# A change to a kernel

A Trainium2 kernel in Tile. Each change is traced through the code before it is run; then its result is given, and at the end why.

## The inputs

From the reference program:

~~~python
D_MODEL = 1024
BATCH = 1
SEQ = 512
DEPTH = 2
N_MIXERS = 2
D_PLE = 256
D_FF = 2816
RMS_EPS = 1e-6
SSD_EXPAND = 2
SSD_D_INNER = SSD_EXPAND * D_MODEL
SSD_HEAD_DIM = 64
SSD_HEADS = SSD_D_INNER // SSD_HEAD_DIM
SSD_GROUPS = 8
SSD_D_STATE = 128
SSD_CONV = 5
SSD_CHUNK = 128
SSD_BC = SSD_GROUPS * SSD_D_STATE
SSD_CONV_DIM = SSD_D_INNER + 4 * SSD_BC
SSD_IN_DIM = SSD_D_INNER + SSD_CONV_DIM + 2 * SSD_HEADS
GRID_W = 64
NA_HEAD_DIM = 64
NA_HEADS = D_MODEL // NA_HEAD_DIM
NA_WIN_ROWS = 8
NA_WIN_COLS = 16
NA_QBLOCK_COLS = 16
NA_KBLOCK_COLS = NA_QBLOCK_COLS + NA_WIN_COLS
NA_RPB_ROWS = 2 * NA_WIN_ROWS - 1
NA_RPB_COLS = 2 * NA_WIN_COLS - 1
N_SSD_LAYERS = (DEPTH + 1) // 2
N_NA_LAYERS = DEPTH // 2
kernel_name = "bidir_hybrid_ssd_natten_macaron"
~~~

The reference program's inputs, by name, type and shape:

~~~text
x: float32 [1, 512, 1024]
p: float32 [2, 1, 512, 256]
ffn1_norm: float32 [2, 1024]
ffn1_w_gu: float32 [2, 1024, 5632]
ffn1_w_down: float32 [2, 2816, 1024]
mix_norm: float32 [2, 1024]
ffn2_norm: float32 [2, 1024]
ffn2_w_gu: float32 [2, 1024, 5632]
ffn2_w_down: float32 [2, 2816, 1024]
ple_norm: float32 [2, 1024]
ple_w_gate: float32 [2, 1024, 1024]
ple_w_proj: float32 [2, 256, 1024]
ple_post_norm: float32 [2, 1024]
ssd_w_in: float32 [1, 1024, 8256]
ssd_conv_w: float32 [1, 5, 6144]
ssd_conv_b: float32 [1, 6144]
ssd_dt_bias: float32 [1, 2, 32]
ssd_a_log: float32 [1, 2, 32]
ssd_d: float32 [1, 32]
ssd_norm: float32 [1, 2048]
ssd_w_out: float32 [1, 2048, 1024]
na_w_qkv: float32 [1, 1024, 3072]
na_q_norm: float32 [1, 64]
na_k_norm: float32 [1, 64]
na_rpb: float32 [1, 16, 15, 31]
na_w_out: float32 [1, 1024, 1024]
~~~

## The kernel

This version passes the check below. Parts that the changes do not touch are left out, as marked.

~~~python
from contextlib import ExitStack
import concourse.bass as bass
import concourse.tile as tile
from concourse import mybir
from concourse._compat import with_exitstack
F32 = mybir.dt.float32
F32R = mybir.dt.float32r
I32 = mybir.dt.int32
AF = mybir.ActivationFunctionType
ALU = mybir.AluOpType
AX = mybir.AxisListType
P = 128
T = 512
D = 1024
KD = D // P
DEPTH = 2
FF = 2816
NF = FF // P
CHUNKS = ((0, 8), (8, 15), (15, 22))
EPS = 1e-6
NH = 32
NG = 8
NC = T // P
NEG = -1.0e30
SCRATCH = 1024
FILL = 12288 - 10016
C_G1, C_GM, C_G2, C_GP, C_GQ = 0, 16, 32, 48, 64
C_SN = 80
C_D = 96
C_CW = 112
C_CB = 352
C_DTB, C_NQ, C_NK = 400, 401, 402
C_N = 403
M_LE, M_GE, M_GT, M_LT, M_ID, M_BLK, M_SEL = 0, 128, 256, 384, 512, 640, 768
M_N = 896
KC0 = (0, 8, 24, 32)
VAR = (0, 1, 1, 2)
@with_exitstack
def trunk(ctx, tc, A, out):
    nc = tc.nc
    v, s, g, te, sy = nc.vector, nc.scalar, nc.gpsimd, nc.tensor, nc.sync
    cp = ctx.enter_context(tc.tile_pool(name="cp", bufs=1))
    sp = ctx.enter_context(tc.tile_pool(name="sp", bufs=12))
    fp = ctx.enter_context(tc.tile_pool(name="fp", bufs=1))
    v.memset(fp.tile([P, FILL // 4], F32, name="fill")[:, :1], 0.0)
    wp = ctx.enter_context(tc.tile_pool(name="wp", bufs=4))
    bp = ctx.enter_context(tc.tile_pool(name="bp", bufs=1))
    ps = ctx.enter_context(tc.tile_pool(name="ps", bufs=2, space=bass.MemoryType.PSUM))
    dp = ctx.enter_context(tc.tile_pool(name="dp", bufs=1, space=bass.MemoryType.DRAM))
    uid = [0]
    def nm(t):
        uid[0] += 1
        return f"{t}{uid[0]}"
    def sm(shape, dt=F32):
        return sp.tile([P] + list(shape), dt, name=nm("sm"), tag="sm", bufs=12)
    def slot(tag, bufs):
        return lambda: bp.tile([P, T], F32, name=nm(tag), tag=tag, bufs=bufs)
    hs, t2, sc, sq = slot("hs", 8), slot("t2", 7), slot("sc", 15), slot("sq", 4)
    def md(dt=F32):
        return bp.tile([P, 2, T], dt, name=nm("md"), tag="md", bufs=24)
    def xa(dt=F32R):
        return md(dt)
    def rt():
        return bp.tile([P, T], F32, name=nm("rt"), tag="rt", bufs=3)
    def bank(tag, bufs):
        return ps.tile([P, T], F32, name=nm("ps"), tag=tag, bufs=bufs)
    mm_bank = lambda: bank("mm", 5)
    px_bank = lambda: bank("px", 3)
    cst = cp.tile([P, C_N], F32, name="cst")
    h = [hs() for _ in range(KD)]
    msk = cp.tile([P, M_N], F32, name="msk")
    ones_d = cp.tile([P, P], F32, name="ones_d")
    v.memset(ones_d, 1.0 / D)
    warm = cp.tile([P, 1], F32, name="warm")
    ident = msk[:, M_ID:M_ID + P]
    def col(i):
        return cst[:, i:i + 1]
    def park(k):
        hd = dp.tile([P, T], F32, name=nm("hd"))
        sy.dma_start(out=hd, in_=h[k])
        h[k] = None
        return hd
    def fetch(k, hd):
        h[k] = hs()
        sy.dma_start(out=h[k], in_=hd)
    stop = A.get("stage", 4 * DEPTH)
    def plan():
        for i in range(stop):
            l, w = divmod(i, 4)
            if w in (0, 2):
                gu, dn = (A["w_gu1"][l], A["w_dn1"][l]) if w == 0 else (A["w_gu2"][l], A["w_dn2"][l])
                for c, (a, b) in enumerate(CHUNKS):
                    for f in range(a, b):
                        yield gu[f, 0]
                        yield gu[f, 1]
                    for a, b in CHUNKS[max(c - 1, 0):c] + CHUNKS[-1:] * (c == len(CHUNKS) - 1):
                        if w == 2 and b == NF:
                            for n in range(2):
                                yield A["w_proj"][l, n]
                        for d in range(KD):
                            yield dn[d, :, a * P:b * P]
            elif w == 3:
                for n in range(KD):
                    yield A["w_gate"][l, n]
            elif l % 2 == 0:
                for n in range(65):
                    yield A["w_in"][n]
                for x in range(2):
                    for d in range(KD):
                        yield A["w_out"][d, :, x * 1024:(x + 1) * 1024]
            else:
                for n in range(24):
                    yield A["w_qkv"][n]
                for d in range(KD):
                    yield A["w_ao"][d]
    todo, raws, ready = plan(), [], []
    def load_unit():
        src = next(todo, None)
        if src is not None:
            raw = wp.tile([P, 1024], F32, name=nm("wr"), tag="wr", bufs=4)
            n = src.shape[-1]
            sy.dma_start(out=raw[:, :n], in_=src)
            raws.append((raw, n))
    def split_unit():
        load_unit()
        if raws:
            raw, n = raws.pop(0)
            hi = wp.tile([P, 1024], F32R, name=nm("wh"), tag="wh", bufs=3)
            s.copy(out=hi[:, :n], in_=raw[:, :n])
            lo = wp.tile([P, 1024], F32R, name=nm("wl"), tag="wl", bufs=3)
            v.tensor_sub(out=lo[:, :n], in0=raw[:, :n], in1=hi[:, :n])
            ready.append((hi, lo))
    def unit():
        while len(ready) < 3 and (raws or not ready):
            split_unit()
        return ready.pop(0)
    def gemm(pt, w, pairs, first=True, last=True, off=0, cols=slice(0, T)):
        hi, lo = w
        n = len(pairs)
        for k, xp in enumerate(pairs):
            sl = slice((off + k) * P, (off + k + 1) * P)
            te.matmul(out=pt, lhsT=hi[:, sl], rhs=xp[:, 0, cols], start=first and k == 0, stop=False)
            te.matmul(out=pt, lhsT=hi[:, sl], rhs=xp[:, 1, cols], start=False, stop=False)
            te.matmul(out=pt, lhsT=lo[:, sl], rhs=xp[:, 0, cols], start=False, stop=last and k == n - 1)
    def split(dst, src, gain):
        if gain is None:
            cast = s.copy(out=dst[:, 0, :], in_=src)
            v.tensor_sub(out=dst[:, 1, :], in0=src, in1=dst[:, 0, :])
        else:
            cast = s.activation(out=dst[:, 0, :], in_=src, func=AF.Copy, scale=gain)
            v.scalar_tensor_tensor(out=dst[:, 1, :], in0=src, scalar=gain, in1=dst[:, 0, :],
                                   op0=ALU.mult, op1=ALU.subtract)
        return cast
    def newton_rsqrt(m, y, a):
        v.tensor_scalar(out=y.bitcast(I32), in0=m.bitcast(I32), scalar1=1, scalar2=None, op0=ALU.arith_shift_right)
        v.tensor_scalar(out=y.bitcast(I32), in0=y.bitcast(I32), scalar1=-1, scalar2=0x5F3759DF,
                        op0=ALU.mult, op1=ALU.add)
        for _ in range(3):
            v.tensor_mul(out=a, in0=y, in1=y)
            v.scalar_tensor_tensor(out=a, in0=a, scalar=-0.5, in1=m, op0=ALU.mult, op1=ALU.mult)
            v.scalar_tensor_tensor(out=y, in0=a, scalar=1.5, in1=y, op0=ALU.add, op1=ALU.mult)
    class SumSq:
        def __init__(self):
            self.acc = None
        def add(self, src, fast=False):
            q = sq()
            s.activation(out=q, in_=src, func=AF.Square)
            if self.acc is None:
                self.acc = q
            else:
                (v if fast else g).tensor_add(out=self.acc, in0=self.acc, in1=q)
        def rsqrt(self, scale=1.0, eps=EPS):
            pt = px_bank()
            te.matmul(out=pt, lhsT=ones_d, rhs=self.acc, start=True, stop=True)
            m, a, y = sc(), sc(), rt()
            v.tensor_scalar(out=m, in0=pt, scalar1=scale, scalar2=eps, op0=ALU.mult, op1=ALU.add)
            newton_rsqrt(m, y, a)
            return y
        def begin(self, scale=1.0, eps=EPS):
            pt = px_bank()
            for c in range(NC):
                te.matmul(out=pt[:, c:c + 1], lhsT=self.acc[:, c * P:(c + 1) * P], rhs=ones_d[:, :1],
                          start=True, stop=True)
            m, a, self.y = sm([NC]), sm([NC]), sm([NC])
            v.tensor_scalar(out=m, in0=pt[:, :NC], scalar1=scale, scalar2=eps, op0=ALU.mult, op1=ALU.add)
            newton_rsqrt(m, self.y, a)
        def end(self):
            pt = px_bank()
            for c in range(NC):
                te.matmul(out=pt[:, c * P:(c + 1) * P], lhsT=self.y[:, c:c + 1].to_broadcast([P, P]), rhs=ident,
                          start=True, stop=True)
            r = rt()
            s.copy(out=r, in_=pt)
            return r
    class Norm:
        def __init__(self, gain, alloc=xa):
            self.gain = gain
            self.alloc = alloc
            self.ss = SumSq()
            self.pairs = []
        def prep(self, k, count=True):
            pr = self.alloc()
            self.last_cast = split(pr, h[k], col(self.gain + k))
            self.pairs.append(pr)
            if count:
                self.count(k)
        def count(self, k):
            self.ss.add(h[k], fast=k == KD - 1)
        def factor(self):
            return self.ss.rsqrt()
        def begin(self, half=False):
            if half:
                self.ss.begin(4.0, 4.0 * EPS)
            else:
                self.ss.begin()
        def end(self):
            return self.ss.end()
    def ffn(norm, nxt, between=lambda: None, first=None):
        R = [None]
        mids = {}
        held = []
        def gate_up(f):
            pg, pu = mm_bank(), mm_bank()
            if first and f == 0:
                first(pg, pu, norm.pairs)
                held.append((f, pg, pu))
                return
            gemm(pg, unit(), norm.pairs)
            gemm(pu, unit(), norm.pairs)
            if R[0] is None:
                R[0] = norm.factor()
            held.append((f, pg, pu))
            while held:
                activate(*held.pop(0))
        def activate(f, pg, pu):
            gm = t2()
            v.tensor_mul(out=gm, in0=pg, in1=R[0])
            sg = sc()
            s.activation(out=sg, in_=gm, func=AF.Silu)
            um = t2()
            v.tensor_mul(out=um, in0=pu, in1=R[0])
            g.tensor_mul(out=um, in0=um, in1=sg)
            m = md(F32R)
            split(m, um, None)
            mids[f] = m
        def down(c, finish=None):
            a, b = CHUNKS[c]
            for d in range(KD):
                pt = mm_bank()
                gemm(pt, unit(), [mids[f] for f in range(a, b)])
                v.scalar_tensor_tensor(out=h[d], in0=pt, scalar=0.5, in1=h[d], op0=ALU.mult, op1=ALU.add)
                if c == len(CHUNKS) - 1:
                    nxt(d)
                if d == 2 and finish is not None:
                    finish()
        for c in range(len(CHUNKS)):
            for f in range(*CHUNKS[c]):
                gate_up(f)
            if c:
                down(c - 1)
        made = between()
        if made is None:
            down(len(CHUNKS) - 1)
            return
        down(len(CHUNKS) - 1, made[1])
        return made[0]
    def ple_proj(l):
        pt_ = xa(F32)
        sy.dma_start(out=pt_, in_=A["p"][l])
        prs = []
        for k in range(2):
            pr = xa()
            split(pr, pt_[:, k, :], None)
            prs.append(pr)
        ss = SumSq()
# ... lines 276 to 288 left out
        def finish():
            r3 = ss.rsqrt(4.0, 4.0 * EPS)
            for n in range(KD):
                v.scalar_tensor_tensor(out=pp[n], in0=pp[n], scalar=col(C_GQ + 8 * l + n), in1=r3,
                                       op0=ALU.mult, op1=ALU.mult)
        return pp, finish
    def ple(l, norm, pp, nxt):
        halves = (slice(0, T // 2), slice(T // 2, T))
        def gate(n, pt, R, cs):
            u = t2()[:, cs]
            v.tensor_mul(out=u, in0=pt, in1=R[:, cs])
            s.activation(out=u, in_=u, func=AF.Tanh)
            v.scalar_tensor_tensor(out=u, in0=u, scalar=1.0, in1=pp[n][:, cs], op0=ALU.add, op1=ALU.mult)
            v.tensor_add(out=h[n][:, cs], in0=h[n][:, cs], in1=u)
        R = None
        for n in range(KD):
# ... lines 305 to 318 left out
            if n == 1:
                R = norm.end()
# ... lines 321 to 325 left out
    def ssd(norm, nxt):
        ccw = cp.tile([P, 288], F32, name="ccw")
        v.tensor_scalar(out=ccw, in0=cst[:, C_CW:C_CW + 288], scalar1=0.5, scalar2=None, op0=ALU.mult)
        ea = cp.tile([P, 64], F32, name="ea")
        sy.dma_start(out=ea, in_=A["alog"].to_broadcast([P, 64]))
        tc.keep_in_program_order(s.activation(out=ea, in_=ea, func=AF.Exp))
        ones_t = cp.tile([P, P], F32, name="ones_t")
        v.memset(ones_t, 1.0)
        hk = list(h)
        hd = [park(k) for k in range(KD)]
# ... lines 336 to 340 left out
        R = norm.end()
# ... lines 342 to 346 left out
        cdec = cp.tile([P, 3, 2, 32], F32, name="cdec")
        crow = dp.tile([2, NH, T], F32, name="crow")
        vrow = dp.tile([2, NH, T], F32, name="vrow")
# ... lines 350 to 402 left out
        ydram = dp.tile([16, P, T], F32, name="ydram")
        ss = SumSq()
        def conv(src, ct, dst, raw):
            if raw:
                xb = t2()
# ... lines 408 to 438 left out
        def bc4(ap):
            return ap.unsqueeze(2).to_broadcast([P, 4, 64])
        def f4(ap):
            return ap.rearrange("p (a b) -> p a b", a=4)
        cs = lambda c: slice(c * P, (c + 1) * P)
        def expo(gi, j):
            hd, dr = 4 * gi + j // 2, j % 2
            cb = hs()
            sy.dma_start(out=cb, in_=crow[dr, hd:hd + 1, :].to_broadcast([P, T]))
            e = sc()
            for c in range(NC):
                s.activation(out=e[:, cs(c)], in_=cb[:, cs(c)], func=AF.Relu, scale=-1.0,
                             bias=cum[:, dr, c, hd:hd + 1])
            s.activation(out=e, in_=e, func=AF.Exp, scale=-1.0)
            return e
        def scan(gi, bt, ct_, xt, zt, e0):
            h0 = 4 * gi
            es = [e0]
            def masked(j):
                g.tensor_mul(out=es[j], in0=es[j], in1=cbm[j % 2])
# ... lines 459 to 536 left out
            def across(j):
                res = []
                for dr in range(2):
                    po = px_bank()
                    vb = hs()
                    for hh in range(2):
                        hd = h0 + 2 * j + hh
                        sy.dma_start(out=vb[hh * 64:(hh + 1) * 64, :],
                                     in_=vrow[dr, hd:hd + 1, :].to_broadcast([64, T]))
                    cc = (1, 2, 3) if dr == 0 else (0, 1, 2)
                    for c in cc:
                        st = c - 1 if dr == 0 else 2 - c
                        o = dr * 256 + j * P
                        te.matmul(out=po[:, cs(c)], lhsT=prev[st][:, o:o + P], rhs=ct_[:, dr, cs(c)],
                                  start=True, stop=True)
                    rg = slice(cc[0] * P, (cc[-1] + 1) * P)
                    v.tensor_mul(out=vb[:, rg], in0=po[:, rg], in1=vb[:, rg])
                    res.append((rg, vb))
                return res
            def gated(j, y, parts):
                for rg, vb in parts:
                    g.tensor_add(out=y[:, rg], in0=y[:, rg], in1=vb[:, rg])
                v.tensor_mul(out=y, in0=y, in1=zt[:, j, :])
                ss.add(y)
                if gi == NG - 1:
                    late.append(y)
                else:
                    sy.dma_start(out=ydram[2 * gi + j], in_=y)
            y = within(0)
            es.append(expo(gi, 5))
            masked(5)
            yield
            gated(0, y, across(0))
            es.append(expo(gi, 6))
            masked(6)
            yield
            es.append(expo(gi, 7))
            masked(7)
            parts = across(1)
            yield
            gated(1, within(1), parts)
            yield
        late = []
        def pairs_of(ks, alloc):
            res = []
            for k in ks:
                if k < 14:
                    yt = t2()
                    sy.dma_start(out=yt, in_=ydram[k])
                else:
                    yt = late[k - 14]
                pr = alloc()
                split(pr, yt, col(C_SN + k))
                res.append(pr)
            return res
        parts = []
        def out_half():
            prs = pairs_of(range(8), xa)
            for d in range(KD):
                pt = mm_bank()
                gemm(pt, unit(), prs)
                if d % 2 == 0:
                    m = md()
                s.copy(out=m[:, d % 2, :], in_=pt)
                parts.append(m[:, d % 2, :])
                yield
        for i, cur in enumerate(project(0)):
            if i == 2:
                steps()
        e0 = expo(0, 0)
        for gi in range(NG):
            beside = project(gi + 1) if gi + 1 < NG else out_half()
            sn = scan(gi, *cur, e0)
            for i, r in enumerate(beside):
                cur = r
                next(sn)
                if i == 6 and gi + 1 < NG:
                    e0 = expo(gi + 1, 0)
        prs = pairs_of(range(8, 16), lambda: md(F32R))
        pts = []
        r2 = None
        for d in range(KD):
            while len(pts) < 3 and d + len(pts) < KD:
                pts.append(mm_bank())
                gemm(pts[-1], unit(), prs)
                if r2 is None and len(pts) == 2:
                    ss.begin(0.5, 4.0 * EPS)
            if r2 is None:
                r2 = ss.end()
            pt = pts.pop(0)
            old = sc()
            sy.dma_start(out=old, in_=hd[d])
            u = t2()
            v.tensor_add(out=u, in0=pt, in1=parts[d])
            g.tensor_mul(out=u, in0=u, in1=r2)
            h[d] = hs()
            rows = "p (r c) -> p r c"
            v.tensor_add(out=h[d].rearrange("p (c r) -> p r c", c=64), in0=old.rearrange(rows, c=64),
                         in1=u.rearrange(rows, c=64))
            nxt(d)
    def attention(norm, nxt):
        hd = [park(k) for k in range(KD)]
        gqk = cp.tile([P, 1], F32, name="gqk")
        v.scalar_tensor_tensor(out=gqk, in0=col(C_NQ), scalar=0.125, in1=col(C_NK), op0=ALU.mult, op1=ALU.mult)
        kz = []
        R = None
        def keys(js):
            nonlocal R
            kst = px_bank()
            raw = []
            for j in js:
                pt = mm_bank()
                gemm(pt, unit(), norm.pairs)
                if R is None:
                    R = norm.factor()
                if j % 2 == 0:
                    kt = md()
                kj = kt[:, j % 2, :]
                v.tensor_mul(out=kj, in0=pt, in1=R)
                q = t2()
                s.activation(out=q, in_=kj, func=AF.Square)
                o = M_SEL + 16 * j + 2 * js[0]
                te.matmul(out=kst[:8], lhsT=msk[:, o:o + 8], rhs=q, start=j == js[0], stop=j == js[-1])
                raw.append(kj)
            m, rk, ra = sc(), sc(), sc()
            v.tensor_scalar(out=m[:8], in0=kst[:8], scalar1=EPS, scalar2=None, op0=ALU.add)
            newton_rsqrt(m[:8], rk[:8], ra[:8])
            rkd = dp.tile([8, T], F32, name=nm("rkd"))
            sy.dma_start(out=rkd, in_=rk[:8])
            for i in range(4):
                rb = sc()
                for a in range(2):
                    r_ = slice(a * 64, (a + 1) * 64)
                    sy.dma_start(out=rb[r_], in_=rkd[2 * i + a:2 * i + a + 1, :].to_broadcast([64, T]))
                kn = hs()
                v.scalar_tensor_tensor(out=kn, in0=raw[i], scalar=gqk, in1=rb, op0=ALU.mult, op1=ALU.mult)
                kz.append(kn)
        def stack_keys(j):
            res = []
            for a in range(2):
                kk = md(F32R)
                src = kz[j][a * 64:(a + 1) * 64, :]
                own, other = slice(a * 64, (a + 1) * 64), slice((1 - a) * 64, (2 - a) * 64)
                s.copy(out=kk[own, 0, :], in_=src)
                s.copy(out=kk[other, 0, :], in_=src)
                for x in (own, other):
                    v.tensor_sub(out=kk[x, 1, :], in0=src, in1=kk[own, 0, :])
                res.append(kk)
            return res
        def stack_queries(qb):
            res = []
            for a in range(2):
                qq = bp.tile([P, T], F32R, name=nm("t2"), tag="t2", bufs=7)
                own, other = slice(a * 64, (a + 1) * 64), slice((1 - a) * 64, (2 - a) * 64)
                s.copy(out=qq[own], in_=qb[own])
                v.tensor_sub(out=qq[other], in0=qb[own], in1=qq[own])
                res.append(qq)
            return res
        made = {}
        def half_gemm(pt, w, half):
            gemm(pt, w, norm.pairs[4 * half:4 * half + 4], first=half == 0, last=half == 1, off=4 * half)
        def project(j):
            bias = []
            for a in range(2):
                bt = md().rearrange("p x k -> p (x k)")[:, :768].rearrange("p (x k) -> p x k", x=3)
                sy.dma_start(out=bt, in_=A["bias"][j, :, 3 * a:3 * a + 3, :])
                bias.append(bt)
            pt, w = mm_bank(), unit()
            half_gemm(pt, w, 0)
            ks = stack_keys(j)
            yield
            half_gemm(pt, w, 1)
            qb = t2()
            v.tensor_mul(out=qb, in0=pt, in1=R)
            qq = sc()
            s.activation(out=qq, in_=qb, func=AF.Square)
            qs = stack_queries(qb)
            yield
            pt, w = mm_bank(), unit()
            half_gemm(pt, w, 0)
            pq = px_bank()
            for b in range(4):
                bs = slice(b * P, (b + 1) * P)
                te.matmul(out=pq[:, bs], lhsT=qq[:, bs], rhs=msk[:, M_BLK:M_BLK + P], start=True, stop=True)
            mq, rq = sm([8]), sm([8])
            v.tensor_scalar(out=mq, in0=pq.rearrange("p (x y) -> p x y", y=64)[:, :, 0], scalar1=EPS, scalar2=None,
                            op0=ALU.add)
            newton_rsqrt(mq, rq, sm([8]))
            yield
            half_gemm(pt, w, 1)
            vt = t2()
            v.tensor_mul(out=vt, in0=pt, in1=R)
            made[j] = (bias, qs, ks, rq, vt)
            yield
        opr = [None] * 8
        def attend(j):
            bias, qs, ks, rq, vt = made.pop(j)
            st, pT = {}, {}
            vk = None
            po = None
            def scores(b):
                pscore = px_bank()
                for a in range(2):
                    for x in range(2):
                        te.matmul(out=pscore[:, a * 256:(a + 1) * 256], lhsT=qs[a][:, b * P:(b + 1) * P],
                                  rhs=ks[a][:, x, KC0[b] * 8:KC0[b] * 8 + 256], start=x == 0, stop=x == 1)
                x = st[b] = sc()
                for a in range(2):
                    sl = slice(a * 256, (a + 1) * 256)
                    v.scalar_tensor_tensor(out=x[:, sl], in0=pscore[:, sl], scalar=rq[:, 2 * b + a:2 * b + a + 1],
                                           in1=bias[a][:, VAR[b], :], op0=ALU.mult, op1=ALU.add)
                mx, su = sm([2]), sm([2])
                v.tensor_reduce(out=mx, in_=x.rearrange("p (a k) -> p a k", a=2), axis=AX.X, op=ALU.max)
                v.tensor_scalar(out=mx, in0=mx, scalar1=-1.0, scalar2=None, op0=ALU.mult)
                for a in range(2):
                    sl = slice(a * 256, (a + 1) * 256)
                    s.activation(out=x[:, sl], in_=x[:, sl], func=AF.Exp, bias=mx[:, a:a + 1],
                                 accum_out=su[:, a:a + 1])
                v.reciprocal(out=su, in_=su)
                for a in range(2):
                    sl = slice(a * 256, (a + 1) * 256)
                    v.tensor_scalar(out=x[:, sl], in0=x[:, sl], scalar1=su[:, a:a + 1], scalar2=None, op0=ALU.mult)
            def values():
                vk_ = md()
                for half in range(2):
                    pv = px_bank()
                    for i in range(4):
                        b, u = 2 * half + i // 2, i % 2
                        k0 = KC0[b] * 8 + u * P
                        te.transpose(out=pv[:, i * P:(i + 1) * P], in_=vt[:, k0:k0 + P], identity=ident)
                    s.copy(out=vk_[:, half, :], in_=pv)
                return vk_.rearrange("p x (i d) -> p (x i) d", d=P)
            def turn(b):
                pp = px_bank()
                x = st.pop(b)
                for i in range(4):
                    te.transpose(out=pp[:, i * P:(i + 1) * P], in_=x[:, i * P:(i + 1) * P], identity=ident)
                y = pT[b] = sc()
                s.copy(out=y, in_=pp)
            def weigh(b):
                y = pT.pop(b)
                for a in range(2):
                    for u in range(2):
                        i = 2 * a + u
                        te.matmul(out=po[a * 64:(a + 1) * 64, b * P:(b + 1) * P],
                                  lhsT=vk[:, 2 * b + u, a * 64:(a + 1) * 64], rhs=y[:, i * P:(i + 1) * P],
                                  start=u == 0, stop=u == 1)
            for t in range(7):
                if t < 4:
                    scores(t)
                if t == 0:
                    vk = values()
                if 2 <= t < 6:
                    turn(t - 2)
                if t == 3:
                    po = px_bank()
                if t >= 3:
                    weigh(t - 3)
                if t == 6:
                    op = opr[j] = md(F32R)
                    split(op, po, None)
                yield
        outs = []
        def out_start():
            for d in range(4):
                pt, w = mm_bank(), unit()
                gemm(pt, w, opr[:3], last=False)
                yield
                gemm(pt, w, opr[3:6], first=False, last=False, off=3)
                outs.append((pt, w))
                yield
        keys(range(4))
        keys(range(4, 8))
        live = []
        for j in range(9):
            beside = project(j) if j < 8 else out_start()
            for _ in beside:
                for x in list(live):
                    if next(x, 0) == 0:
                        live.remove(x)
            if j < 8:
                live.append(attend(j))
        for x in live:
            list(x)
        for d in range(KD):
            if d < 4:
                pt, w = outs[d]
                gemm(pt, w, opr[6:], first=False, off=6)
            else:
                pt = mm_bank()
                gemm(pt, unit(), opr)
            fetch(d, hd[d])
            v.tensor_add(out=h[d], in0=pt, in1=h[d])
            nxt(d)
    done = lambda d: sy.dma_start(out=out[:, d, :], in_=h[d])
    gains = [c + 8 * l for l in range(DEPTH) for c in (C_G1, C_GM, C_G2, C_GP)]
    n = Norm(C_G1)
    begun = [(next(todo),) + tuple(wp.tile([P, 1024], dt, name=nm(t), tag=t, bufs=b)
                                   for t, dt, b in (("wr", F32, 4), ("wh", F32R, 3), ("wl", F32R, 3)))
             for _ in range(2)]
    wcols = (slice(0, 512), slice(512, 1024))
    s.dma_start(out=cst[:, :C_GM], in_=A["cst"][:, :C_GM])
    s.activation(out=warm, in_=ones_d[:, 0:1], func=AF.Silu)
    for k in range(KD):
        sy.dma_start(out=h[k], in_=A["x"][:, k, :])
        if k in (0, 3):
            for src, raw, hi, lo in begun:
                sy.dma_start(out=raw[:, wcols[k // 3]], in_=src[:, wcols[k // 3]])
    load_unit()
    load_unit()
    sy.dma_start(out=cst[:, C_GM:], in_=A["cst"][:, C_GM:])
    sy.dma_start(out=msk, in_=A["msk"])
    for k in range(KD):
        n.prep(k, False)
        if k in (0, 3):
            for src, raw, hi, lo in begun:
                sl = wcols[k // 3]
                s.copy(out=hi[:, sl], in_=raw[:, sl])
                last_lo = v.tensor_sub(out=lo[:, sl], in0=raw[:, sl], in1=hi[:, sl])
    def first(pg, pu, pairs):
        for k in range(KD):
            for pt, (src, raw, hi, lo) in zip((pg, pu), begun):
                gemm(pt, (hi, lo), pairs[k:k + 1], first=k == 0, last=k == KD - 1, off=k)
        with tc.issue_after(n.last_cast.ins):
            for k in range(KD):
                n.count(k)
    for i in range(stop):
        l, w = divmod(i, 4)
        last = i == stop - 1
        m = None if last else Norm(gains[i + 1], (lambda: md(F32R)) if w == 2 else xa)
        nxt = done if last else m.prep
        if w == 0:
            ffn(n, nxt, first=first if i == 0 else None)
        elif w == 1:
            (ssd if l % 2 == 0 else attention)(n, nxt)
        elif w == 2:
            pp = ffn(n, nxt, lambda: ple_proj(l))
        else:
            ple(l, n, pp, nxt)
        n = m
def prepare(inp):
    import numpy as np
    def units(w):
        k, n = w.shape[0] // P, w.shape[1] // P
        return w.reshape(k, P, n, P).transpose(2, 1, 0, 3).reshape(n, P, k * P)
    f = {k: np.asarray(a) for k, a in inp.items()}
    o = {}
    o["x"] = f["x"][0].T.reshape(KD, P, T).transpose(1, 0, 2)
    p = f["p"][:, 0].reshape(DEPTH, 8, 64, 2, P)
    o["p"] = p.transpose(0, 4, 3, 2, 1).reshape(DEPTH, P, 2, T)
# ... lines 887 to 894 left out
    wi = units(np.concatenate([wi, np.zeros((D, 64), wi.dtype)], 1))
    order = [64]
    for gi in range(NG):
        order += [32 + gi, 48 + gi, 40 + gi, 56 + gi, 16 + 2 * gi, 17 + 2 * gi, 2 * gi, 2 * gi + 1]
    o["w_in"] = wi[order]
    o["w_out"] = units(f["ssd_w_out"][0])
    wq = units(f["na_w_qkv"][0])
    order = list(range(8, 16))
    for j in range(8):
        order += [j, 16 + j]
    o["w_qkv"] = wq[order]
    o["w_ao"] = units(f["na_w_out"][0])
    cst = np.zeros((P, C_N), np.float32)
# ... lines 908 to 935 left out
    qi, r, kj, kr = np.ix_(np.arange(16), np.arange(8), np.arange(32), np.arange(8))
# ... lines 937 to 946 left out
def kernel(**inputs):
# ... lines 948 to 952 left out
    A = {k[3:-5]: nc.dram_tensor(k, a.shape, mybir.dt.from_np(a.dtype), kind="ExternalInput").ap()
         for k, a in arrays.items()}
    out = nc.dram_tensor("out_0_dram", (P, KD, T), F32, kind="ExternalOutput").ap()
# ... lines 956 to 961 left out
~~~

## The check

Each version is built for the chip and then run in the instruction-level simulator with its race detector on. The run must end, and the outputs must be finite and agree with the reference within bounds. A version can fail by a data race, a semaphore race, a deadlock, NaN or inf, wrong values, a read of memory that it has not written, or a refusal by the build. The simulator fills memory that was never written with NaN and refuses most reads of bytes that still belong to an earlier tile. Tile gives a tile its slot at its first write; tiles of one tag take their slots in the order in which the code first writes them, while other ready work may be reordered; a deadlock over slots is found when the kernel is built.

## Change 1, to the kernel above

~~~diff
--- before.py
+++ after.py
@@ -113,7 +113,7 @@
                     yield A["w_qkv"][n]
                 for d in range(KD):
                     yield A["w_ao"][d]
-    todo, raws, ready = plan(), [], []
+    todo, raws, ready, splits = plan(), [], [], []
     def load_unit():
         src = next(todo, None)
         if src is not None:
@@ -126,7 +126,7 @@
         if raws:
             raw, n = raws.pop(0)
             hi = wp.tile([P, 1024], F32R, name=nm("wh"), tag="wh", bufs=3)
-            s.copy(out=hi[:, :n], in_=raw[:, :n])
+            splits.append(s.copy(out=hi[:, :n], in_=raw[:, :n]))
             lo = wp.tile([P, 1024], F32R, name=nm("wl"), tag="wl", bufs=3)
             v.tensor_sub(out=lo[:, :n], in0=raw[:, :n], in1=hi[:, :n])
             ready.append((hi, lo))
@@ -204,8 +204,8 @@
             self.pairs.append(pr)
             if count:
                 self.count(k)
-        def count(self, k):
-            self.ss.add(h[k], fast=k == KD - 1)
+        def count(self, k, fast=False):
+            self.ss.add(h[k], fast=fast or k == KD - 1)
         def factor(self):
             return self.ss.rsqrt()
         def begin(self, half=False):
@@ -220,12 +220,21 @@
         mids = {}
         held = []
         def gate_up(f):
-            pg, pu = mm_bank(), mm_bank()
-            if first and f == 0:
-                first(pg, pu, norm.pairs)
+            pg = mm_bank()
+            if not (first and R[0] is None and f == 2):
+                pu = mm_bank()
+            if first and f < 2:
                 held.append((f, pg, pu))
+                if f == 1:
+                    first([p for x in held for p in x[1:]], norm.pairs)
+                    norm.begin()
                 return
             gemm(pg, unit(), norm.pairs)
+            if first and R[0] is None:
+                R[0] = norm.end()
+                while held:
+                    activate(*held.pop(0))
+                pu = mm_bank()
             gemm(pu, unit(), norm.pairs)
             if R[0] is None:
                 R[0] = norm.factor()
@@ -580,12 +589,12 @@
         def pairs_of(ks, alloc):
             res = []
             for k in ks:
+                pr = alloc()
                 if k < 14:
-                    yt = t2()
+                    yt = pr[:, 1, :].bitcast(F32)
                     sy.dma_start(out=yt, in_=ydram[k])
                 else:
                     yt = late[k - 14]
-                pr = alloc()
                 split(pr, yt, col(C_SN + k))
                 res.append(pr)
             return res
@@ -623,15 +632,17 @@
                     ss.begin(0.5, 4.0 * EPS)
             if r2 is None:
                 r2 = ss.end()
+                for k in range(KD):
+                    old = sc()
+                    sy.dma_start(out=old, in_=hd[k])
+                    g.tensor_mul(out=parts[k], in0=parts[k], in1=r2)
+                    g.tensor_add(out=parts[k], in0=parts[k], in1=old)
             pt = pts.pop(0)
-            old = sc()
-            sy.dma_start(out=old, in_=hd[d])
             u = t2()
-            v.tensor_add(out=u, in0=pt, in1=parts[d])
-            g.tensor_mul(out=u, in0=u, in1=r2)
+            v.tensor_mul(out=u, in0=pt, in1=r2)
             h[d] = hs()
             rows = "p (r c) -> p r c"
-            v.tensor_add(out=h[d].rearrange("p (c r) -> p r c", c=64), in0=old.rearrange(rows, c=64),
+            v.tensor_add(out=h[d].rearrange("p (c r) -> p r c", c=64), in0=parts[d].rearrange(rows, c=64),
                          in1=u.rearrange(rows, c=64))
             nxt(d)
     def attention(norm, nxt):
@@ -668,30 +679,10 @@
                 for a in range(2):
                     r_ = slice(a * 64, (a + 1) * 64)
                     sy.dma_start(out=rb[r_], in_=rkd[2 * i + a:2 * i + a + 1, :].to_broadcast([64, T]))
-                kn = hs()
-                v.scalar_tensor_tensor(out=kn, in0=raw[i], scalar=gqk, in1=rb, op0=ALU.mult, op1=ALU.mult)
+                v.scalar_tensor_tensor(out=rb, in0=raw[i], scalar=gqk, in1=rb, op0=ALU.mult, op1=ALU.mult)
+                kn = md(F32R)
+                split(kn, rb, None)
                 kz.append(kn)
-        def stack_keys(j):
-            res = []
-            for a in range(2):
-                kk = md(F32R)
-                src = kz[j][a * 64:(a + 1) * 64, :]
-                own, other = slice(a * 64, (a + 1) * 64), slice((1 - a) * 64, (2 - a) * 64)
-                s.copy(out=kk[own, 0, :], in_=src)
-                s.copy(out=kk[other, 0, :], in_=src)
-                for x in (own, other):
-                    v.tensor_sub(out=kk[x, 1, :], in0=src, in1=kk[own, 0, :])
-                res.append(kk)
-            return res
-        def stack_queries(qb):
-            res = []
-            for a in range(2):
-                qq = bp.tile([P, T], F32R, name=nm("t2"), tag="t2", bufs=7)
-                own, other = slice(a * 64, (a + 1) * 64), slice((1 - a) * 64, (2 - a) * 64)
-                s.copy(out=qq[own], in_=qb[own])
-                v.tensor_sub(out=qq[other], in0=qb[own], in1=qq[own])
-                res.append(qq)
-            return res
         made = {}
         def half_gemm(pt, w, half):
             gemm(pt, w, norm.pairs[4 * half:4 * half + 4], first=half == 0, last=half == 1, off=4 * half)
@@ -703,14 +694,15 @@
                 bias.append(bt)
             pt, w = mm_bank(), unit()
             half_gemm(pt, w, 0)
-            ks = stack_keys(j)
             yield
             half_gemm(pt, w, 1)
             qb = t2()
             v.tensor_mul(out=qb, in0=pt, in1=R)
             qq = sc()
             s.activation(out=qq, in_=qb, func=AF.Square)
-            qs = stack_queries(qb)
+            qs = [bp.tile([P, T], F32R, name=nm("hs"), tag="hs", bufs=8) for _ in range(2)]
+            s.copy(out=qs[0], in_=qb)
+            v.tensor_sub(out=qs[1], in0=qb, in1=qs[0])
             yield
             pt, w = mm_bank(), unit()
             half_gemm(pt, w, 0)
@@ -726,20 +718,19 @@
             half_gemm(pt, w, 1)
             vt = t2()
             v.tensor_mul(out=vt, in0=pt, in1=R)
-            made[j] = (bias, qs, ks, rq, vt)
+            made[j] = (bias, qs, kz[j], rq, vt)
             yield
         opr = [None] * 8
         def attend(j):
-            bias, qs, ks, rq, vt = made.pop(j)
+            bias, qs, kj, rq, vt = made.pop(j)
             st, pT = {}, {}
-            vk = None
-            po = None
             def scores(b):
                 pscore = px_bank()
-                for a in range(2):
-                    for x in range(2):
-                        te.matmul(out=pscore[:, a * 256:(a + 1) * 256], lhsT=qs[a][:, b * P:(b + 1) * P],
-                                  rhs=ks[a][:, x, KC0[b] * 8:KC0[b] * 8 + 256], start=x == 0, stop=x == 1)
+                for i, (x, y) in enumerate(((0, 0), (0, 1), (1, 0))):
+                    for a in range(2):
+                        r_ = slice(a * 64, (a + 1) * 64)
+                        te.matmul(out=pscore[:, a * 256:(a + 1) * 256], lhsT=qs[x][r_, b * P:(b + 1) * P],
+                                  rhs=kj[r_, y, KC0[b] * 8:KC0[b] * 8 + 256], start=i == 0 and a == 0, stop=i == 2)
                 x = st[b] = sc()
                 for a in range(2):
                     sl = slice(a * 256, (a + 1) * 256)
@@ -755,17 +746,16 @@
                 v.reciprocal(out=su, in_=su)
                 for a in range(2):
                     sl = slice(a * 256, (a + 1) * 256)
-                    v.tensor_scalar(out=x[:, sl], in0=x[:, sl], scalar1=su[:, a:a + 1], scalar2=None, op0=ALU.mult)
-            def values():
-                vk_ = md()
-                for half in range(2):
-                    pv = px_bank()
-                    for i in range(4):
-                        b, u = 2 * half + i // 2, i % 2
-                        k0 = KC0[b] * 8 + u * P
-                        te.transpose(out=pv[:, i * P:(i + 1) * P], in_=vt[:, k0:k0 + P], identity=ident)
-                    s.copy(out=vk_[:, half, :], in_=pv)
-                return vk_.rearrange("p x (i d) -> p (x i) d", d=P)
+                    g.tensor_scalar(out=x[:, sl], in0=x[:, sl], scalar1=su[:, a:a + 1], scalar2=None, op0=ALU.mult)
+            vk_ = md()
+            def values(half):
+                pv = px_bank()
+                for i in range(4):
+                    b, u = 2 * half + i // 2, i % 2
+                    k0 = KC0[b] * 8 + u * P
+                    te.transpose(out=pv[:, i * P:(i + 1) * P], in_=vt[:, k0:k0 + P], identity=ident)
+                s.copy(out=vk_[:, half, :], in_=pv)
+            vk = vk_.rearrange("p x (i d) -> p (x i) d", d=P)
             def turn(b):
                 pp = px_bank()
                 x = st.pop(b)
@@ -773,29 +763,29 @@
                     te.transpose(out=pp[:, i * P:(i + 1) * P], in_=x[:, i * P:(i + 1) * P], identity=ident)
                 y = pT[b] = sc()
                 s.copy(out=y, in_=pp)
-            def weigh(b):
-                y = pT.pop(b)
-                for a in range(2):
+            def weigh(po):
+                for b in range(4):
+                    y = pT.pop(b)
                     for u in range(2):
-                        i = 2 * a + u
-                        te.matmul(out=po[a * 64:(a + 1) * 64, b * P:(b + 1) * P],
-                                  lhsT=vk[:, 2 * b + u, a * 64:(a + 1) * 64], rhs=y[:, i * P:(i + 1) * P],
-                                  start=u == 0, stop=u == 1)
-            for t in range(7):
-                if t < 4:
-                    scores(t)
-                if t == 0:
-                    vk = values()
-                if 2 <= t < 6:
-                    turn(t - 2)
-                if t == 3:
-                    po = px_bank()
-                if t >= 3:
-                    weigh(t - 3)
-                if t == 6:
-                    op = opr[j] = md(F32R)
-                    split(op, po, None)
+                        for a in range(2):
+                            i = 2 * a + u
+                            te.matmul(out=po[a * 64:(a + 1) * 64, b * P:(b + 1) * P],
+                                      lhsT=vk[:, 2 * b + u, a * 64:(a + 1) * 64], rhs=y[:, i * P:(i + 1) * P],
+                                      start=b == 0 and u == 0, stop=u == 1)
+            for x in range(2):
+                scores(2 * x)
+                scores(2 * x + 1)
+                values(x)
                 yield
+            for x in range(2):
+                turn(2 * x)
+                turn(2 * x + 1)
+                yield
+            po = px_bank()
+            weigh(po)
+            op = opr[j] = md(F32R)
+            split(op, po, None)
+            yield
         outs = []
         def out_start():
             for d in range(4):
@@ -831,35 +821,52 @@
     done = lambda d: sy.dma_start(out=out[:, d, :], in_=h[d])
     gains = [c + 8 * l for l in range(DEPTH) for c in (C_G1, C_GM, C_G2, C_GP)]
     n = Norm(C_G1)
-    begun = [(next(todo),) + tuple(wp.tile([P, 1024], dt, name=nm(t), tag=t, bufs=b)
-                                   for t, dt, b in (("wr", F32, 4), ("wh", F32R, 3), ("wl", F32R, 3)))
-             for _ in range(2)]
-    wcols = (slice(0, 512), slice(512, 1024))
+    begun = [(next(todo), wp.tile([P, 1024], F32, name=nm("wr"), tag="wr", bufs=4)) +
+             tuple(md(F32R).rearrange("p a b -> p (a b)") for _ in range(2)) for _ in range(4)]
     s.dma_start(out=cst[:, :C_GM], in_=A["cst"][:, :C_GM])
     s.activation(out=warm, in_=ones_d[:, 0:1], func=AF.Silu)
-    for k in range(KD):
-        sy.dma_start(out=h[k], in_=A["x"][:, k, :])
-        if k in (0, 3):
-            for src, raw, hi, lo in begun:
-                sy.dma_start(out=raw[:, wcols[k // 3]], in_=src[:, wcols[k // 3]])
-    load_unit()
-    load_unit()
+    def half(x):
+        return slice(512 * x, 512 * x + 512)
+    def bring(u, x):
+        sy.dma_start(out=begun[u][1][:, half(x)], in_=begun[u][0][:, half(x)])
+    def cut(u, x):
+        src, raw, hi, lo = begun[u]
+        cast = s.copy(out=hi[:, half(x)], in_=raw[:, half(x)])
+        v.tensor_sub(out=lo[:, half(x)], in0=raw[:, half(x)], in1=hi[:, half(x)])
+        return cast
+    order = (0, (0, 0), (1, 0), 1, (2, 0), (3, 0), 2, 3, (0, 1), (1, 1), 4, 5, (2, 1), (3, 1), 6, 7)
+    for o in order:
+        if isinstance(o, int):
+            sy.dma_start(out=h[o], in_=A["x"][:, o, :])
+        else:
+            bring(*o)
+    for _ in range(3):
+        load_unit()
     sy.dma_start(out=cst[:, C_GM:], in_=A["cst"][:, C_GM:])
     sy.dma_start(out=msk, in_=A["msk"])
-    for k in range(KD):
-        n.prep(k, False)
-        if k in (0, 3):
-            for src, raw, hi, lo in begun:
-                sl = wcols[k // 3]
-                s.copy(out=hi[:, sl], in_=raw[:, sl])
-                last_lo = v.tensor_sub(out=lo[:, sl], in0=raw[:, sl], in1=hi[:, sl])
-    def first(pg, pu, pairs):
-        for k in range(KD):
-            for pt, (src, raw, hi, lo) in zip((pg, pu), begun):
-                gemm(pt, (hi, lo), pairs[k:k + 1], first=k == 0, last=k == KD - 1, off=k)
-        with tc.issue_after(n.last_cast.ins):
+    for o in order:
+        if isinstance(o, int):
+            n.prep(o, False)
+        else:
+            last_cut = cut(*o)
+    def first(pts, pairs):
+        done_ = [0] * 4
+        here, cut_ = 0, [0] * 4
+        for o in order:
+            if isinstance(o, int):
+                here = o + 1
+            else:
+                cut_[o[0]] += 1
+            for u in range(4):
+                while done_[u] < min(here, 4 * cut_[u]):
+                    k = done_[u]
+                    gemm(pts[u], begun[u][2:], pairs[k:k + 1], first=k == 0, last=k == KD - 1, off=k)
+                    done_[u] += 1
+        while len(ready) < 3:
+            split_unit()
+        with tc.issue_after(splits[-1].ins):
             for k in range(KD):
-                n.count(k)
+                n.count(k, True)
     for i in range(stop):
         l, w = divmod(i, 4)
         last = i == stop - 1
~~~

### Trace

1. Hunks in order.
- `splits` is added and records each weight cast made in `split_unit`.
- `count` gains `fast`.
- `gate_up`: the first FFN holds f=0,1 ("mm" banks), then uses `begin`/`end`.
- `pairs_of`: `ydram[k]` lands in half 1 of the "md" pair.
- SSD tail: `parts` is scaled on GpSimd, `old` comes from "sc".
- `keys`: `kn` becomes an "md" hi/lo pair; `stack_keys` and `stack_queries` are removed.
- `project`: `qs` is two "hs" tiles.
- `scores`: six matmuls on 64 partitions each into `pscore`; normalisation moves to GpSimd.
- `values` runs per half; `weigh` gets a new order and new flags; five yields.
- Start-up: four units, raw in "wr", hi/lo in "md", new DMA order, new `first`.

2. Start-up slots. `begun` takes 4 of 4 "wr" slots and 8 "md" tiles, each [P,2,512] viewed as 1024 columns. `n.prep` adds 8, so 16 of 24. Can the three `load_unit()` calls block for ever? They need "wr" slots, which `cut(0,1)`, `cut(1,1)` and `cut(2,1)` free. `cut` reads only `raw` and `hi`, and all eight `bring` DMAs are issued before the loads. `prep` reads `col(0..7)`, inside `cst[:, :C_GM]`, loaded on the scalar queue. No cycle forms.

3. `first` run by hand. o=0 sets here=1. (0,0) gives u0 k=0, (1,0) gives u1 k=0. o=1 advances both to k=1. (2,0) and (3,0) catch up with k=0,1. o=2 and o=3 bring all to done=4. (0,1) has min(4,8)=4 and does nothing. o=4,5 advance u0 and u1 to 6. (2,1) and (3,1) reach 6, and o=6,7 finish at 8. Columns k*128 with k≥4 are read only after the second cut. `pts` is [pg0,pu0,pg1,pu1], matching the plan order gu[0,0], gu[0,1], gu[1,0], gu[1,1]. Three `split_unit` calls fill `ready` to 3 of 3 "wh"/"wl" slots, so `splits[-1]` exists.

4. "mm" banks, 5 slots. f=0 and f=1 hold 4; at f=2 `pg` is the fifth and `pu` is deferred. `R[0] = norm.end()` uses "px", then `activate` reads and frees the four held banks, and only then comes `pu = mm_bank()`. `begin()` with scale 1 takes the mean of squares per token through `ones_d[:, :1]` and then its `newton_rsqrt`, and `end` spreads that result over all partitions. That is the factor `rsqrt` gave. "md" peak later in the FFN: 8 pairs + 8 + 7 mids = 23, with `begun` freed by then. It fits.

5. `pairs_of`. The DMA writes an F32 view, so there is no cast on the sync queue. `split` writes half 0 from `src`, then `scalar_tensor_tensor` reads `src` and writes `dst[:, 1, :]`: the same bytes, element for element, after the cast it depends on through `in1`. The final writer of half 1 is that F32R output. For k=14,15 `late` is the source as before. Most other "md" users during `scan` are left out; the "md" count of this function is unchanged.

6. SSD tail. Old: old + (pt+parts)·r2. New: `parts` = parts·r2 + old, then h = parts + pt·r2. These are equal. The block runs once, at d=0, under `if r2 is None`. `parts[k]`, `r2` (from `s.copy(out=r, in_=pt)`) and `old` are all SBUF, so GpSimd may touch them; the PSUM read `pt` stays on VectorE. Each `old` is freed by its add.

7. Attention slots. In the second `keys` call: 8 pairs + 4 `kn` + 2 `kt` + 4 new `kn` = 18 "md". `attend(j)` has five steps and `project` has four yields, so step 5 falls in the first yield of `project(j+2)`. At the first yield of `project(j+1)`: 8 pairs, 8−j `kz`, j `opr`, 4 bias tiles and 2 `vk_` = 22 of 24, for j=1, j=4 and j=6 alike. "hs": `h` is parked, and at most 4 `qs` tiles are live out of 8. "sc": 4 `pT`, up to 4 `st`, plus `qq`, under 15. Each "px" bank is read in the step that fills it. No deadlock appears.

8. `keys` in place: `out=rb, in1=rb` after both half DMAs have written `rb`; both SBUF inputs start at partition 0. The removed stacks held only copies and subtractions into their own tiles, with nothing else waiting on them.

9. `scores` values. For head a the sum is hi·hi + hi·lo + lo·hi over 64 channels; only the lo·lo term is dropped, as in `gemm`. Is `start=i == 0 and a == 0` enough? The output has 128 partitions. The Trainium skill, "PSUM — Partial Sum Buffer", states that a first matmul clears the written-bits of the whole bank on the quadrants it writes, and that a later matmul overwrites where the bit is clear. So (i=0,a=1) overwrites columns 256..511, and i=1,2 accumulate. Key columns for b=3 are 256..512, in range. By the written bits alone, the arithmetic holds if the writes are ordered.

10. Are those writes ordered? a=0 takes `lhsT=qs[x][0:64, ...]` and `rhs=kj[0:64, ...]`; a=1 takes partitions 64..127. The Trainium skill, "TensorE: Matmul & The Clock Gate", states that the row tile follows the operands' start partition and that matmuls in distinct row groups run concurrently. So a=0 is row tile 0 and a=1 is row tile 64. Both write `pscore`, one [P,512] fp32 tile, which is one 2 KiB bank, on all four quadrants. The loop alternates a=0,1,0,1,0,1 with no other instruction between them. The Trainium skill, "PSUM — Partial Sum Buffer", states that different row tiles may not access one bank at the same time, that software must synchronise them, and that such writes collide from 4 fp32 columns up; here each has 256. Disjoint columns do not help. Tile gives two TensorE instructions queue order only, and no line adds a wait or a second PSUM tile. The old code stacked operands to 128 partitions and so used one full-array tile. This is a PSUM bank conflict, first in `attend(0)`, `scores(0)`, between (i=0,a=0) and (i=0,a=1).

11. Remaining places. `weigh`: operands span 128 partitions, and outputs go to partitions 0..63 and 64..127, which are column tiles in different quadrants. `start` at b=0,u=0 fires once for each a and clears its own two quadrants; by the written bits alone, b=1..3 overwrite at u=0 and add at u=1. `vk` index 2b+u = 0..7 is written by `values(0)` and `values(1)` before step 5. `g.tensor_scalar` has `x` and `su` in SBUF, both written earlier in `scores`.

12. Weighing. Slot counts close for "wr", "md", "mm" and "hs", and pool sizes are unchanged. Layer 0 shows no fault on the printed lines. The fault found is step 10, present in every `scores` call on every schedule and first met in layer 1's attention. The forecast is a failure by a PSUM bank conflict between two row tiles.

Verdict before the run: it fails with a data race (chance of passing: 14 in 100).

### Result

The version failed with a data race.

~~~text
PsumBankConflict: PSUM bank conflict (core 0): PE WRITE(ps2358_13591) and the earlier PE WRITE(ps2358_13591) both use PSUM bank 7, partitions 0-31, and nothing orders them: the earlier instruction is PE instruction #7894 and engine PE is only synchronized with PE instructions through #7871. PSUM collision: two Tensor Engine matmuls from different row tiles (stationary operands at SBUF partitions 0 and 64, tiling mode 64x128) write the same PSUM bank quadrant (partitions 0-127 and 0-127) without ordering. The PE array runs different row tiles of one tiling mode concurrently; on trn2 this is NRT error 1004 (PSUM_COLLISION) at 4 or more fp32 columns per matmul and silently wrong sums at 1-2 columns.
Prior Instruction I-13592 :  PE Matmult out=[dt.float32@ps2358_13591_set:[[512, 128], [1, 256]]] in=[dt.float32r@md2290_13259_set:[[1024, 64], [1, 256]], dt.float32r@hs2340_13510_set:[[512, 64], [1, 128]]] start_tensor_calc=True stop_tensor_calc=False tile_size=(64, 128) tile_position=(0, 0) 
Current Instruction I-13593 :  PE Matmult out=[dt.float32@ps2358_13591_set+256:[[512, 128], [1, 256]]] in=[dt.float32r@md2290_13259_set+65536:[[1024, 64], [1, 256]], dt.float32r@hs2340_13510_set+32768:[[512, 64], [1, 128]]] start_tensor_calc=False stop_tensor_calc=False tile_size=(64, 128) tile_position=(64, 0) 
~~~

## Why change 1 failed

Another version passed the same check. Against the failing version:

~~~diff
--- before.py
+++ after.py
@@ -724,17 +724,22 @@
         def attend(j):
             bias, qs, kj, rq, vt = made.pop(j)
             st, pT = {}, {}
-            def scores(b):
-                pscore = px_bank()
-                for i, (x, y) in enumerate(((0, 0), (0, 1), (1, 0))):
-                    for a in range(2):
-                        r_ = slice(a * 64, (a + 1) * 64)
-                        te.matmul(out=pscore[:, a * 256:(a + 1) * 256], lhsT=qs[x][r_, b * P:(b + 1) * P],
-                                  rhs=kj[r_, y, KC0[b] * 8:KC0[b] * 8 + 256], start=i == 0 and a == 0, stop=i == 2)
+            def scores(bs):
+                pscore = [px_bank() for _ in range(2)]
+                for n, b in enumerate(bs):
+                    for i, (x, y) in enumerate(((0, 0), (0, 1), (1, 0))):
+                        for a in range(2):
+                            r_ = slice(a * 64, (a + 1) * 64)
+                            te.matmul(out=pscore[a][:, n * 256:(n + 1) * 256], lhsT=qs[x][r_, b * P:(b + 1) * P],
+                                      rhs=kj[r_, y, KC0[b] * 8:KC0[b] * 8 + 256], start=i == 0 and n == 0,
+                                      stop=i == 2 and n == 1)
+                for n, b in enumerate(bs):
+                    soften(b, [p[:, n * 256:(n + 1) * 256] for p in pscore])
+            def soften(b, pscore):
                 x = st[b] = sc()
                 for a in range(2):
                     sl = slice(a * 256, (a + 1) * 256)
-                    v.scalar_tensor_tensor(out=x[:, sl], in0=pscore[:, sl], scalar=rq[:, 2 * b + a:2 * b + a + 1],
+                    v.scalar_tensor_tensor(out=x[:, sl], in0=pscore[a], scalar=rq[:, 2 * b + a:2 * b + a + 1],
                                            in1=bias[a][:, VAR[b], :], op0=ALU.mult, op1=ALU.add)
                 mx, su = sm([2]), sm([2])
                 v.tensor_reduce(out=mx, in_=x.rearrange("p (a k) -> p a k", a=2), axis=AX.X, op=ALU.max)
@@ -771,10 +776,9 @@
                             i = 2 * a + u
                             te.matmul(out=po[a * 64:(a + 1) * 64, b * P:(b + 1) * P],
                                       lhsT=vk[:, 2 * b + u, a * 64:(a + 1) * 64], rhs=y[:, i * P:(i + 1) * P],
-                                      start=b == 0 and u == 0, stop=u == 1)
+                                      start=b == 0 and u == 0, stop=b == 3 and u == 1)
             for x in range(2):
-                scores(2 * x)
-                scores(2 * x + 1)
+                scores((2 * x, 2 * x + 1))
                 values(x)
                 yield
             for x in range(2):
~~~

In `scores`, both heads write one tile, `pscore = px_bank()`, 512 fp32 columns, one bank. The change slices both operands by `r_ = slice(a * 64, (a + 1) * 64)`. The Trainium skill, "PSUM — Partial Sum Buffer", states the rule: different row tiles may not use one bank at once, and software must order them. The message agrees.

I-13592 is i=0, a=0: start set, `tile_position=(0, 0)`. I-13593 is i=0, a=1: output at +256, operands at +65536 = 64·1024 and +32768 = 64·512, `tile_position=(64, 0)`. The offsets have no column part, so b=0; the call is likely `attend(0)`. Both write partitions 0-127 with only queue order between them.

The kernel before the change also filled both halves of `pscore`, but `stack_keys` and `stack_queries` made its operands 128 partitions deep, so one tile position served all its matmuls.

The repair, `pscore = [px_bank() for _ in range(2)]` with `out=pscore[a][:, n * 256:(n + 1) * 256]`, gives each row tile its own bank. The call `scores((2 * x, 2 * x + 1))` lets two query blocks share it by columns. This cures the fault. The changed `stop` in `weigh` does not bear on it.

A chip would be harmed (not run): that page reports error 1004 from 4 fp32 columns per matmul, and these have 256.

The trace in hindsight. Step 10 decided it. It derived the row tiles 0 and 64 from the operand slices and named the pair the message prints, (i=0,a=0) and (i=0,a=1). The "md" counts 16, 23, 18 and 22 recount as given.

Step 5 left the "md" use in `scan` open because those lines are left out, and step 12 cleared layer 0 on printed lines only. The passing version keeps the start-up, `pairs_of` and the SSD tail unchanged, so those doubts close for the check. It also relies on step 9's argument, one `start` per bank with later columns overwriting. No second fault was named.

To carry over. When a change shrinks matmul operands to partition slices such as 0-63 and 64-127, read the row tile from each operand's start partition and check that different row tiles write different PSUM tiles. Disjoint columns of one bank and queue order do not separate them.
